# A change to a kernel

A Trainium2 kernel in Tile for eight cores. Each change is traced through the code before it is run; then its result is given, and at the end why.

## The inputs

From the reference program:

~~~python
D_MODEL = 1024
BATCH = 1
SEQ = 512
DEPTH = 1
EPS = 1e-6
GLA_HEADS = 4
GLA_DK = 64
GLA_DV = 128
GLA_GATE_RANK = 16
GLA_TAU = 16.0
GLA_CHUNK = 64
DSA_HEADS = 8
DSA_Q_RANK = 256
DSA_KV_RANK = 128
DSA_HEAD_DIM = 64
DSA_V_DIM = 64
IDX_HEADS = 8
IDX_DIM = 32
DSA_TOPK_MAX = 256
Q_BLOCK = 128
MLSTM_HEADS = 4
MLSTM_DQK = 64
MLSTM_DV = 128
MLSTM_CONV = 4
MLSTM_CHUNK = 64
N_EXPERTS = 64
TOP_K = 6
N_GROUPS = 8
TOPK_GROUPS = 4
EXPERT_FF = 256
SHARED_FF = 256
ROUTED_SCALE = 2.5
TOKEN_BLOCK = 128
GLA_QK = GLA_HEADS * GLA_DK
GLA_V = GLA_HEADS * GLA_DV
DSA_V = DSA_HEADS * DSA_V_DIM
MLSTM_QK = MLSTM_HEADS * MLSTM_DQK
MLSTM_V = MLSTM_HEADS * MLSTM_DV
IN_SIZES = (GLA_QK, GLA_QK, GLA_V, GLA_V, GLA_GATE_RANK,
            DSA_Q_RANK, DSA_KV_RANK, IDX_DIM, IDX_HEADS,
            MLSTM_QK, MLSTM_QK, MLSTM_V, MLSTM_HEADS, MLSTM_HEADS, MLSTM_V,
            3 * D_MODEL)
N_IN = sum(IN_SIZES)
kernel_name = 'hybrid_gla_dsa_mlstm_moe'
~~~

The reference program's inputs, by name, type and shape, before any split over the cores:

~~~text
x: bfloat16 [1, 512, 1024]
c: bfloat16 [1, 1024]
ada_w: bfloat16 [1, 1024, 6144]
ada_b: bfloat16 [1, 6144]
norm_mix: bfloat16 [1, 1024]
norm_ffn: bfloat16 [1, 1024]
w_in: bfloat16 [1, 1024, 6592]
gla_w_a2: bfloat16 [1, 16, 256]
gla_b_a: bfloat16 [1, 256]
gla_norm: bfloat16 [1, 512]
dsa_norm_q: bfloat16 [1, 256]
dsa_norm_kv: bfloat16 [1, 128]
dsa_w_uq: bfloat16 [1, 256, 8, 64]
dsa_w_uk: bfloat16 [1, 128, 8, 64]
dsa_w_uv: bfloat16 [1, 128, 8, 64]
dsa_w_qi: bfloat16 [1, 256, 8, 32]
mlstm_conv: bfloat16 [1, 4, 512]
mlstm_b_i: bfloat16 [1, 4]
mlstm_b_f: bfloat16 [1, 4]
mlstm_norm: bfloat16 [1, 512]
w_up_a: bfloat16 [1, 512, 1024]
w_up_b: bfloat16 [1, 512, 1024]
w_up_c: bfloat16 [1, 512, 1024]
w_o: bfloat16 [1, 1024, 1024]
router_w: bfloat16 [1, 1024, 64]
router_bias: bfloat16 [1, 64]
exp_w_gate: bfloat16 [1, 64, 1024, 256]
exp_w_up: bfloat16 [1, 64, 1024, 256]
exp_w_down: bfloat16 [1, 64, 256, 1024]
sh_w_gate: bfloat16 [1, 1024, 256]
sh_w_up: bfloat16 [1, 1024, 256]
sh_w_down: bfloat16 [1, 256, 1024]
norm_final: bfloat16 [1024]
~~~

## The kernel

This version passes the check below. Parts that the changes do not touch are left out, as marked.

~~~python
import ml_dtypes
import numpy as np
import concourse.bass as bass
import concourse.tile as tile
from concourse import mybir
F32 = mybir.dt.float32
BF = mybir.dt.bfloat16
F16 = mybir.dt.float16
I32 = mybir.dt.int32
ALU = mybir.AluOpType
ACT = mybir.ActivationFunctionType
AX = mybir.AxisListType
GROUPS = [list(range(8))]
NEG = -1.0e30
EPS = 1e-6
_DBG = None
def input_shard_spec():
    all8 = ("core_a", "core_b", "hbm")
    return {
        "ada_w": (None, None, all8),
        "ada_b": (None, all8),
    }
# ... lines 23 to 60 left out
def _core_table():
# ... lines 62 to 65 left out
    for r in range(8):
# ... lines 67 to 73 left out
        R = np.arange(8)
# ... lines 75 to 86 left out
        rows.append(np.concatenate(parts, axis=1))
    return np.stack(rows).astype(np.float32), off, np.stack(poss)
def kernel(tc, ins, outs):
    nc = tc.nc
    V, S, G, T = nc.vector, nc.scalar, nc.gpsimd, nc.tensor
    Q = nc.sync
# ... lines 93 to 99 left out
    for s_ in range(2):
# ... lines 101 to 116 left out
    h2d = nc.dram_tensor("h2d", [512, 1024], BF)
    pid = nc.sync.partition_id()
    def W(name):
        return ins[name]
    from contextlib import ExitStack
    outer = ExitStack()
    with outer:
        P = outer.enter_context(tc.tile_pool(name="persist", bufs=1))
        PS = outer.enter_context(tc.tile_pool(name="psum", bufs=2, space=bass.MemoryType.PSUM))
        PJ = outer.enter_context(tc.tile_pool(name="psumj", bufs=2, space=bass.MemoryType.PSUM))
        PD = outer.enter_context(tc.tile_pool(name="psumd", bufs=4, space=bass.MemoryType.PSUM))
        def ps(dt=F32):
            n = 512 if dt == F32 else 1024
            return PS.tile([128, n], dt, tag="ps", name="ps")
        def pj2(dt=F32):
            return PJ.tile([128, 512], dt, tag="pj", name="pj")
        def pq4(dt=F32):
            n = 512 if dt == F32 else 1024
            return PD.tile([128, n], dt, tag="pd", name="pd")
        def dbg(name, ap):
            if _DBG is not None:
                _DBG(nc, name, ap)
        wst_stack = ExitStack()
        WS = outer.enter_context(tc.tile_pool(name="wstream", bufs=4))
        L_ = outer.enter_context(tc.tile_pool(name="late", bufs=1))
        M_ = wst_stack.enter_context(tc.tile_pool(name="mixer", bufs=1))
        SC = wst_stack.enter_context(tc.tile_pool(name="scratch", bufs=4))
        def scr(shape, dt, name):
            return SC.tile(shape, dt, tag="s2k", name=name)
        def allgather(*pairs):
            with tc.collective(replica_groups=GROUPS, shared_outs=[d for d, _ in pairs], sems=1) as c:
                (recv,) = c.sems
                inc = 0
                for d, s_ in pairs:
                    inc += c.remote_dma_broadcast_einops(d, s_, remote_sem=recv, repeat="R p f -> S p R f")
                c.wait_inc(recv, inc, acquire=[d for d, _ in pairs])
        def alltoall(dst, src_, pat):
            with tc.collective(replica_groups=GROUPS, shared_outs=[dst], sems=1) as c:
                (recv,) = c.sems
                inc = c.remote_dma_broadcast_einops(dst, src_, remote_sem=recv, rearrange=pat)
                c.wait_inc(recv, inc, acquire=[dst])
        ms = ExitStack()
        ET = mybir.EngineType
        ms.enter_context(tc.manual_schedule(engines={ET.PE, ET.Activation, ET.DVE, ET.SP, ET.Pool}))
        rows1 = M_.tile([22, 128], BF, name="rows1")
        identb = P.tile([128, 128], BF, name="identb")
        xn = M_.tile([67, 1024], BF, name="xn")
# ... lines 164 to 170 left out
        def adachunk(i):
            t_ = WS.tile([128, 8, 520], BF, tag="w", name="adaw")
            Q.dma_start(t_[:, :, 0:384], W("ada_w")[0].rearrange("(k p) n -> p k n", p=128)[:, :, i * 384:i * 384 + 384])
            adaw.append(t_)
# ... lines 175 to 178 left out
        def wchunk(c0, c1, after=None):
            t_ = WS.tile([128, 8, 520], BF, tag="w", name="wch")
            if after is not None:
                S.copy(t_[0:1, 0, 0:1], after)
            Q.dma_start(t_[:, :, 0:c1 - c0], win[:, :, c0:c1])
            return t_
        w0 = wchunk(1552, 1976)
        rows = M_.tile([29, 128], BF, name="rows")
# ... lines 187 to 196 left out
        NR = n
        wsm = M_.tile([128, 8, 24], BF, name="wsm")
        wqi = M_.tile([128, 2, 256], BF, name="wqi", tag="wq")
        wa2 = M_.tile([16, 256], BF, name="wa2")
        bif = M_.tile([4, 2], BF, name="bif")
        convw = M_.tile([16, 128], BF, name="convw")
# ... lines 203 to 206 left out
        ctab = P.tile([128, ctab_np.shape[1]], F32, name="ctab")
        ptab = P.tile([128, ptab_np.shape[2]], F32, name="ptab")
        wuk = M_.tile([128, 512], BF, name="wuk")
        wuq = M_.tile([128, 2, 512], BF, name="wuq")
        wuv = M_.tile([128, 512], BF, name="wuv")
        fhb = M_.tile([128, 2, 128], BF, name="fhb")
        posb = M_.tile([2, 512], BF, name="posb")
        slb = M_.tile([2, 4, 128], BF, name="slb")
        def cc_(k):
            o, w = coff[k]
            return ctab[:, o:o + w]
        def pc_(k):
            o, w = poff[k]
            return ptab[:, o:o + w]
        ident = cc_("ident")
        onest = P.tile([128, 128], F32, name="onest")
        G.memset(onest[:], 1.0)
        ones = onest[:]
        z = M_.tile([128, 3, 64], F32, name="z")
        G.memset(z[:, 2, :], 0.0)
        STM = M_.tile([128, 260], F32, name="STM")
        G.memset(STM[:, 258:260], 0.0)
        E = M_.tile([128, 7, 2, 64], F32, name="E")
        G.memset(E[:, 0, :, :], 0.0)
        identh = P.tile([128, 128], F16, name="identh")
        G.tensor_copy(identh[:], identb[:])
        FILL = {}
        def fl(key, t_, c0=0):
            with nc.named_scope("fl." + key):
                for _ in range(FILL.get(key, 0)):
                    T.matmul(t_[:, c0:c0 + 128], identb[:], identb[:], start=True, stop=True)
        def rsqrt(pool, name, src_, w, parts=128, scale=None, eps=EPS):
            va = pool.tile([parts, w], F32, name=name + "_var")
            r = pool.tile([parts, w], F32, name=name + "_r")
            t_ = pool.tile([parts, w], F32, name=name + "_t")
# ... lines 242 to 253 left out
        ssq = M_.tile([67, 1], F32, name="ssq")
        pvt = ps(BF)
        T.transpose(pvt[:, 0:22], rows1[:], identb[0:22, 0:22])
        vec1 = P.tile([128, 22], F32, name="vec1")
        V.tensor_copy(vec1[:], pvt[:, 0:22])
        cst = M_.tile([128, 8], F32, name="cst")
# ... lines 260 to 262 left out
        chl = M_.tile([128, 8, 2], BF, name="chl")
# ... lines 264 to 273 left out
        mod_own = M_.tile([128, 6], F32, name="mod_own")
# ... lines 275 to 281 left out
        mod = P.tile([128, 8, 6], F32, name="mod")
# ... lines 283 to 286 left out
        dg = M_.tile([67, 2, 67], BF, name="dg")
# ... lines 288 to 290 left out
        def pxs(k):
            return pxr[k // 4][:, (k % 4) * 67:(k % 4) * 67 + 67]
# ... lines 293 to 298 left out
        wqd = M_.tile([128, 2, 8, 4, 32], BF, name="wqd", tag="a4")
        A1 = P.tile([128, 8], F32, name="A1")
        V.scalar_tensor_tensor(A1[:], sc1, 1.0, vec1[:, 14:22], op0=ALU.add, op1=ALU.mult)
        h = M_.tile([128, 8, 67], F32, name="h")
        HL = M_.tile([128, 8, 2, 64], BF, name="HL", tag="hl2")
        HH = M_.tile([128, 8, 2, 3], BF, name="HH")
# ... lines 305 to 315 left out
        vec = P.tile([128, 64], F32, name="vec")
# ... lines 317 to 319 left out
        def vv(k):
            o, c = roff[k]
            return vec[:, o:o + c]
        def accT(dst, lhs):
            for k in range(8):
                for hl in range(2):
                    T.matmul(dst, lhs(k), HL[:, k, hl, :], start=(k == 0 and hl == 0), stop=(k == 7 and hl == 1))
        def projA(wt, offs):
            pp = pj2()
            for i, o in enumerate(offs):
                accT(pp[:, i * 64:i * 64 + 64], lambda k, o=o: wt[:, k, o:o + 128])
            return pp
        def projF(wt):
            pp = pj2()
            for i in range(4):
                for k in range(8):
                    T.matmul(pp[:, i * 64:i * 64 + 64], wt[:, k, i * 128:i * 128 + 128], hh16[:, k, :], start=(k == 0), stop=(k == 7))
            return pp
        def projN(dst, wt):
            pp = pj2()
            for k in range(8):
                T.matmul(pp[:], HL[:, k, :, :].rearrange("p a t -> p (a t)"), wt[:, k, 0:512], start=(k == 0), stop=(k == 7))
            lo_ = scr([64, 512], F32, "projlo")
            S.copy(dst, pp[0:64, :])
            S.copy(lo_[:], pp[64:128, :])
            G.tensor_tensor(dst, dst, lo_[:], op=ALU.add)
        def v4(ap):
            return ap.rearrange("p (a t) -> p a t", t=64)
# ... lines 348 to 350 left out
        KKb = M_.tile([128, 64], BF, name="KKb")
# ... lines 352 to 354 left out
        KX = M_.tile([128, 8, 64], BF, name="KX")
# ... lines 356 to 359 left out
        c3h = M_.tile([128, 3, 64], BF, name="c3h")
        c3l = M_.tile([128, 3, 64], BF, name="c3l")
# ... lines 362 to 376 left out
        Qb = M_.tile([128, 512], BF, name="Qb", tag="q1")
        S.copy(Qb[:], pqi[:])
        V.tensor_tensor(Qb[64:128, :], pqi[64:128, :], Qb[64:128, :], op=ALU.subtract)
        wix = M_.tile([128, 4], F32, name="wix")
# ... lines 381 to 386 left out
        ckr = M_.tile([128, 64], F32, name="ckr")
# ... lines 388 to 390 left out
        sq3 = M_.tile([128, 3, 64], F32, name="sq3")
# ... lines 392 to 396 left out
        iacc = M_.tile([128, 512], F32, name="iacc", tag="f2")
        def idx(g):
            pi_ = pq4()
            if g == 0:
                fl("idx0", pi_)
            T.matmul(pi_[:], Qb[:, g * 128:g * 128 + 128], kxv, start=True, stop=True)
            RG = scr([128, 512], F32, "RG")
            S.activation(RG[:], pi_[:], ACT.Relu)
            if g:
                V.scalar_tensor_tensor(iacc[:], RG[:], wix[:, g:g + 1], iacc[:], op0=ALU.mult, op1=ALU.add)
            else:
                V.tensor_scalar(iacc[:], RG[:], wix[:, g:g + 1], None, op0=ALU.mult)
# ... lines 409 to 420 left out
        Iw = M_.tile([128, 256], F32, name="Iw")
# ... lines 422 to 425 left out
        cmm = M_.tile([128, 256], F32, name="cmm")
        G.tensor_scalar(cmm[:], pc_("cmask"), NEG, None, op0=ALU.add)
        ckv = M_.tile([128, 64], F32, name="ckv")
        KVH = M_.tile([128, 8, 64], BF, name="KVH")
        KVL = M_.tile([128, 8, 64], BF, name="KVL")
        rowp = M_.tile([4, 8, 64], F32, name="rowp")
        la = M_.tile([128, 3, 64], F32, name="la")
        lt = M_.tile([128, 3, 64], F32, name="lt")
        cum = M_.tile([128, 3, 64], F32, name="cum")
        dk = M_.tile([128, 2, 64], F32, name="dk")
        qdec = M_.tile([128, 2, 64], F32, name="qdec")
        hh16 = M_.tile([128, 8, 64], F16, name="hh16")
        STG = M_.tile([128, 258], F32, name="STG")
        cg = cum[:, 0:2, :]
        o = {}
        def g_kv():
            o["rqk"] = rqk = M_.tile([128, 128], F32, name="rqk")
            qva = M_.tile([128, 128], F32, name="qva")
            qt = M_.tile([128, 128], F32, name="qt")
# ... lines 445 to 459 left out
        def g_log():
            alrhl = M_.tile([16, 2, 64], BF, name="alrhl")
# ... lines 462 to 492 left out
        def g_topk():
            AB = M_.tile([128, 128], F32, name="AB")
            Iz = M_.tile([128, 256], F32, name="Iz")
# ... lines 496 to 502 left out
            Bt = M_.tile([128, 128], F32, name="Bt")
            V.tensor_copy(Bt[0:64, :], AB[64:128, :])
            V.tensor_copy(Bt[64:128, :], AB[0:64, :])
            mn = M_.tile([128, 136], F32, name="mn")
# ... lines 507 to 509 left out
            thr = M_.tile([128, 4], F32, name="thr")
# ... lines 511 to 514 left out
            cnt = M_.tile([128, 2], F32, name="cnt")
# ... lines 516 to 526 left out
            o["mneg"] = M_.tile([128, 256], BF, name="mneg", tag="q1")
# ... lines 528 to 530 left out
        def g_lat():
# ... lines 532 to 534 left out
            wukT = M_.tile([128, 4, 128], BF, name="wukT", tag="uk")
# ... lines 536 to 543 left out
            qhl = M_.tile([128, 4, 2, 2, 64], BF, name="qhl")
# ... lines 545 to 555 left out
            o["qlh"] = M_.tile([128, 512], BF, name="qlh", tag="wq")
            o["qll"] = M_.tile([128, 512], BF, name="qll")
# ... lines 558 to 562 left out
            o["ckn"] = ckn = M_.tile([128, 2, 4, 128], BF, name="ckn")
# ... lines 564 to 569 left out
        def g_att():
            ckh = KVH[:].rearrange("p r t -> p (r t)")
            ckl = KVL[:].rearrange("p r t -> p (r t)")
            pTs = M_.tile([128, 4, 512], F16, name="pTs", tag="a4")
            sx = M_.tile([128, 4, 4], F32, name="sx")
# ... lines 575 to 591 left out
            for g in range(4):
                pl = pls[g]
                V.tensor_reduce(sx[:, g, 0:1], pl[:], axis=AX.X, op=ALU.max, negate=True)
                pb = M_.tile([128, 512], F16, name="pb", bufs=4)
# ... lines 596 to 621 left out
            olh = M_.tile([128, 512], BF, name="olh", tag="uk")
            oll = M_.tile([128, 512], BF, name="oll")
# ... lines 624 to 632 left out
            o["obhl"] = obhl = M_.tile([128, 4, 2, 64], BF, name="obhl")
# ... lines 634 to 640 left out
        def g_proj():
            cw = M_.tile([128, 4, 4], F32, name="cw")
            pcw = PJ.tile([128, 1024], BF, tag="pj", name="pcw")
# ... lines 644 to 652 left out
            craw = M_.tile([128, 4, 67], F32, name="craw")
            S.copy(craw[:, :, 3:67], v4(pcr[:, 0:256]))
            S.activation(craw[:, :, 0:3], pcr[:, 256:268].rearrange("p (a t) -> p a t", t=3), ACT.Copy, scale=pc_("halo"))
            conv = M_.tile([128, 4, 64], F32, name="conv")
            ctmp = M_.tile([128, 4, 64], F32, name="ctmp")
# ... lines 658 to 669 left out
            o["vc"] = M_.tile([64, 512], F32, name="vc")
# ... lines 671 to 676 left out
            o["qs"] = M_.tile([128, 2, 64], F32, name="qs")
            o["ka"] = M_.tile([128, 2, 64], F32, name="kaT")
# ... lines 679 to 684 left out
            o["va"] = M_.tile([64, 512], F32, name="va")
# ... lines 686 to 688 left out
            gn = M_.tile([128, 8], F32, name="gn")
            S.activation(gn[:], vec[:, roff["gla_norm"][0]:roff["gla_norm"][0] + 8], ACT.Copy, scale=0.5)
            o["gga"] = gga = M_.tile([128, 4, 64], F32, name="gga")
            o["ggc"] = ggc = M_.tile([128, 4, 64], F32, name="ggc")
            gaS = M_.tile([128, 4, 64], F32, name="gaS")
# ... lines 694 to 702 left out
            o["gat"] = gat = M_.tile([128, 24, 64], F32, name="gat")
            for c in range(6):
# ... lines 705 to 708 left out
                else:
                    nm = ("w_up_c", "w_up_a", "w_up_b")[c - 3]
                    t_ = WS.tile([128, 4, 1024], BF, tag="w", name=nm)
# ... lines 712 to 718 left out
                yield
        def state_mm(dst, kn, vsrc, key):
            for i in range(2):
                p_ = ps()
                fl(key + str(i), p_)
                T.matmul(p_[:, 0:256], kn[:, i, :], vsrc[:, i * 256:i * 256 + 256], start=True, stop=True)
                for j in range(2):
                    S.copy(dst[64 * j:64 * j + 64, i * 128:i * 128 + 128], p_[64 * j:64 * j + 64, j * 128:j * 128 + 128])
        def g_ml():
# ... lines 728 to 731 left out
            o["aw"] = aw = M_.tile([64, 2, 4], F32, name="aw")
            S.copy(aw[:], pa[0:64, 0:8].rearrange("p (a b) -> p a b", b=4))
            yield
            qkc = M_.tile([128, 4, 64], F32, name="qkc")
# ... lines 736 to 739 left out
            o["qcm"] = qcm = M_.tile([128, 2, 2, 64], F32, name="qcm")
# ... lines 741 to 747 left out
            kws = M_.tile([64, 4, 64], F32, name="kws")
# ... lines 749 to 757 left out
            o["STMA"] = STMA = M_.tile([128, 8, 260], F32, name="STMA", tag="stma")
            allgather((STMA[:], STM[:]))
            yield
        def g_gla():
            G.tensor_tensor(dk[:], dk[:], o["ka"][:], op=ALU.mult)
            yield
            kdn = M_.tile([64, 2, 128], F32, name="kdn")
# ... lines 765 to 771 left out
            o["STGA"] = STGA = M_.tile([128, 8, 258], F32, name="STGA")
            allgather((STGA[:], STG[:]))
            yield
        def g_glai():
# ... lines 776 to 786 left out
            KE = M_.tile([128, 7, 2, 64], F32, name="KE")
            EM = M_.tile([128, 7, 2, 64], F32, name="EM")
            o["qdm"] = qdm = M_.tile([128, 2, 2, 64], F32, name="qdm")
# ... lines 790 to 798 left out
            o["PG"] = PG = M_.tile([64, 4, 64], F32, name="PG")
# ... lines 800 to 811 left out
        SS = None
        nst = M_.tile([128, 2], F32, name="nst")
        wM = M_.tile([128, 2, 8], F32, name="wM")
        wG = M_.tile([128, 2, 8], F32, name="wG")
        def g_cml():
            STMA = o["STMA"]
            tri = pc_("tri").rearrange("p (a b) -> p a b", b=8)
            mt = M_.tile([4, 8, 8], F32, name="mt")
            mr = M_.tile([4, 40], F32, name="mr")
# ... lines 821 to 834 left out
            o["rexp"] = rexp = M_.tile([4, 3, 4, 64], F32, name="rexp")
# ... lines 836 to 845 left out
            o["SS"] = SS = M_.tile([128, 2, 2, 128], F32, name="SS", tag="f2")
            nt = M_.tile([128, 2, 8], F32, name="nt")
            V.tensor_tensor(nt[:], wM[:], STMA[:, :, 256:258].rearrange("p r a -> p a r"), op=ALU.mult)
            V.tensor_reduce(nst[:], nt[:], axis=AX.X, op=ALU.add)
            pd_ = M_.tile([128, 7, 2, 128], F32, name="pd1", tag="pd")
# ... lines 851 to 855 left out
        def g_cgl():
            STGA = o["STGA"]
            SS = o["SS"]
            tri = pc_("tri").rearrange("p (a b) -> p a b", b=8)
            tg = M_.tile([128, 2, 8, 8], F32, name="tg")
# ... lines 861 to 866 left out
            pd_ = M_.tile([128, 7, 2, 128], F32, name="pd0", tag="pd")
# ... lines 868 to 872 left out
        def head_out(key, name, pnum, gg, add_den):
            sqn = M_.tile([128, 256], F32, name=name + "_sq")
# ... lines 875 to 883 left out
            else:
                dsum = M_.tile([128, 2], F32, name=name + "_ds")
                V.tensor_tensor(dsum[:], pst[:, 0:2], add_den, op=ALU.add)
                r = rsqrt(M_, name, dsum[:], 2, eps=1e-37)
            dgr = M_.tile([128, 2, 128], F32, name=name + "_dg")
# ... lines 889 to 895 left out
            tt_ = M_.tile([128, 256], F32, name=name + "_tt")
            V.tensor_tensor(tt_[:], pR[:, 0:256], gg[:].rearrange("p a t -> p (a t)"), op=ALU.mult)
            V.tensor_tensor(tt_[:], tt_[:], pnum[:, 0:256], op=ALU.mult)
            o[key] = hl_ = M_.tile([128, 4, 2, 64], BF, name=name + "_hl")
# ... lines 900 to 903 left out
        def g_mout():
# ... lines 905 to 910 left out
            Wm = M_.tile([64, 4, 64], F32, name="Wm")
# ... lines 912 to 924 left out
            enm = M_.tile([128, 2], F32, name="enm")
            S.activation(enm[:], psc[:, 256:258], ACT.Exp)
            qcw = M_.tile([128, 256], F32, name="qcw")
            V.tensor_tensor(qcw[:], qcm[:].rearrange("p i j t -> p (i j t)"), wie[:], op=ALU.mult)
            PM = M_.tile([64, 4, 64], F32, name="PM")
# ... lines 930 to 942 left out
            dn = M_.tile([128, 2], F32, name="dn")
# ... lines 944 to 948 left out
        def g_gout():
            po = pq4()
            fl("o1", po)
            va, PG, SS, qdm = o["va"], o["PG"], o["SS"], o["qdm"]
            for hh in range(4):
                T.matmul(po[:, hh * 64:hh * 64 + 64], va[:, hh * 128:hh * 128 + 128], PG[:, hh, :], start=True, stop=False)
                T.matmul(po[:, hh * 64:hh * 64 + 64], SS[:, 0, hh // 2, :], qdm[:, hh // 2, hh % 2, :], start=False, stop=True)
            yield
            yield from head_out("oahl", "oar", po, o["gga"], None)
        mix = M_.tile([128, 8, 64], F32, name="mix")
        def g_up():
            for bi, (nm, key, gsec) in enumerate((("w_up_c", "ochl", 2), ("w_up_a", "oahl", 0))):
                wt = o[nm]
                hl_ = o[key]
                for hf in range(2):
# ... lines 964 to 975 left out
                    if bi:
                        V.tensor_tensor(mix[:, sl_, :], mix[:, sl_, :], dst, op=ALU.add)
                    yield
        xT = P.tile([128, 8, 64], F32, name="xT")
        g1h = P.tile([128, 8], F32, name="g1h")
        A2 = P.tile([128, 8], F32, name="A2")
        def g_misc():
            pxt = ps()
            for k in range(8):
                T.matmul(pxt[:, k * 64:k * 64 + 64], xn[0:64, k * 128:k * 128 + 128], identb[0:64, 0:64], start=True, stop=True)
            S.copy(xT[:], v4(pxt[:]))
            G.tensor_scalar(g1h[:], g1, 0.5, None, op0=ALU.mult)
            G.tensor_scalar(A2[:], sc2, 1.0, None, op0=ALU.add)
            G.tensor_tensor(A2[:], A2[:], vv("norm_ffn"), op=ALU.mult)
            yield
        gens = dict(T=g_topk(), Z=g_log(), K=g_kv(), L=g_lat(), A=g_att(), P=g_proj(), M=g_ml(), G=g_gla(), I=g_glai(),
                    m=g_cml(), g=g_cgl(), O=g_mout(), o=g_gout(), U=g_up(), X=g_misc())
        def emit(seq):
            for ch in seq.split():
                nrep = 1
                if ch[0].isdigit():
                    nrep, ch = int(ch[:-1]), ch[-1]
                for _ in range(nrep):
                    next(gens[ch])
        emit("K Z T T Z T T T P T T L Z T T P Z T M I T T M P I L G T P M L T M T G T A T G T P m A A P A A A I P A m I A g m g A O I g O A I P P I O o O O o O o P P o O P X o U U U U")
        wos = []
        for hf in range(2):
            wo = WS.tile([128, 8, 512], BF, tag="w", name="wo")
            Q.dma_start(wo[:], W("w_o")[0].rearrange("(k p) n -> p k n", p=128)[:, :, hf * 512:hf * 512 + 512])
            wos.append(wo)
        rw = L_.tile([128, 8, 64], BF, name="rw")
        Q.dma_start(rw[:], W("router_w")[0].rearrange("(k p) n -> p k n", p=128))
        rbb = L_.tile([64, 64], BF, name="rbb")
        Q.dma_start(rbb[:], W("router_bias")[0:1, :].broadcast_to([64, 64]))
        mt = L_.tile([128, 28], F32, name="mt")
# ... lines 1011 to 1014 left out
        def mine(src_, i):
            return src_[bass.ds(pid, 1), i, :, :, :].rearrange("o p k n -> p (o k) n")
        ews = []
        for i in range(2):
            t_ = WS.tile([128, 8, 520], BF, tag="w", name="ewt")
            Q.dma_start(t_[:, :, 0:256], mine(wgs, i))
            Q.dma_start(t_[:, :, 256:512], mine(wus, i))
            ews.append(t_)
        shgu = WS.tile([128, 8, 520], BF, tag="w", name="shgu")
        wt, obhl, gat = o["w_up_b"], o["obhl"], o["gat"]
        mixhl = M_.tile([128, 8, 2, 64], BF, name="mixhl", tag="hl2")
        for hf in range(2):
# ... lines 1027 to 1038 left out
            S.copy(mixhl[:, sl_, 0, :], mix[:, sl_, :])
            V.tensor_tensor(mixhl[:, sl_, 1, :], mix[:, sl_, :], mixhl[:, sl_, 0, :], op=ALU.subtract)
        x2 = P.tile([128, 8, 64], F32, name="x2")
        sq2 = scr([128, 8, 64], F32, "sq2")
# ... lines 1043 to 1045 left out
        for hf in range(2):
            pu = pq4()
            fl("wo%d" % hf, pu)
            pus.append(pu)
            for i in range(4):
                for k in range(8):
# ... lines 1052 to 1054 left out
        for hf in range(2):
# ... lines 1056 to 1064 left out
            V.tensor_tensor(xa[:, sl_, :], x2[:, sl_, :], A2[:, sl_].unsqueeze(2).to_broadcast([128, 4, 64]), op=ALU.mult)
        dbg("x2", x2[:].rearrange("p a b -> p (a b)"))
        r2 = rsqrt(M_, "r2", pr2[:, 0:64], 64, 128, 1.0 / 1024)
        h2h = P.tile([128, 8, 64], BF, name="h2h")
        h2l = L_.tile([128, 8, 64], BF, name="h2l")
        for hf in range(2):
            sl_ = slice(4 * hf, 4 * hf + 4)
            V.tensor_tensor(xa[:, sl_, :], xa[:, sl_, :], r2[:].unsqueeze(1).to_broadcast([128, 4, 64]), op=ALU.mult)
            for k in range(4 * hf, 4 * hf + 4):
                if hf == 0:
                    S.activation(h2h[:, k, :], xa[:, k, :], ACT.Identity, bias=sh2[:, k:k + 1])
                else:
                    V.tensor_scalar(h2h[:, k, :], xa[:, k, :], sh2[:, k:k + 1], None, op0=ALU.add)
        H2 = P.tile([128, 8, 8, 64], BF, name="H2")
        gsend = P.tile([128, 64], BF, name="gsend")
        ghi = P.tile([128, 64], BF, name="ghi")
        GT = P.tile([128, 8, 64], BF, name="GT")
# ... lines 1082 to 1085 left out
        hts_ = WS.tile([128, 8, 520], BF, tag="w", name="hts")
# ... lines 1087 to 1090 left out
        H2f = H2[:].rearrange("p r k t -> p r (k t)")
        moe_x = ExitStack()
        cc1 = moe_x.enter_context(tc.collective(replica_groups=GROUPS, shared_outs=[H2f, h2d[:], GT[:]], sems=3))
        if True:
            sem1, sem2, sem3 = cc1.sems
            inc1 = cc1.remote_dma_broadcast_einops(H2f, h2h[:].rearrange("p k t -> p (k t)"), remote_sem=sem1, repeat="R p f -> S p R f")
            inc2 = cc1.remote_dma_broadcast_einops(h2d[:].rearrange("(r t) (a b) -> r t a b", t=64, a=2), hts, remote_sem=sem2,
                                                 repeat="R t a b -> S R t a b")
            cc1.wait_inc(sem1, inc1, acquire=[H2f])
            cc1.wait_inc(sem2, inc2, acquire=[h2d[:]])
        for k in range(8):
            V.scalar_tensor_tensor(h2l[:, k, :], xa[:, k, :], sh2[:, k:k + 1], h2h[:, k, :], op0=ALU.add, op1=ALU.subtract)
        wst_stack.close()
        x_stack = ExitStack()
        X2 = x_stack.enter_context(tc.tile_pool(name="moe", bufs=1, reuse_waits="tile"))
        b_stack = ExitStack()
        X = b_stack.enter_context(tc.tile_pool(name="blocks", bufs=1, reuse_waits="tile"))
        EW = X.tile([128, 6, 8, 512], BF, name="EW")
        WD = X.tile([128, 6, 2, 1024], BF, name="WD")
        def ewload(i):
            Q.dma_start(EW[:, i, :, 0:256], mine(wgs, i + 2))
            Q.dma_start(EW[:, i, :, 256:512], mine(wus, i + 2))
        ewload(0)
        V.tensor_copy(EW[0:1, 1, 0, 0:1], h2l[0:1, 7, 0:1])
        QG = X.tile([7, 2, 512], F16, name="QG")
# ... lines 1116 to 1121 left out
        sc_ = L_.tile([64, 64], F32, name="sc_")
        S.activation(sc_[:], prt[0:64, 0:64], ACT.Exp, scale=-1.0)
        V.tensor_scalar(sc_[:], sc_[:], 1.0, None, op0=ALU.add)
        V.reciprocal(sc_[:], sc_[:])
        sel = L_.tile([64, 64], F32, name="sel")
        V.tensor_tensor(sel[:], sc_[:], rbb[:], op=ALU.add)
        g8 = L_.tile([64, 8, 8], F32, name="g8")
        for g in range(8):
            V.max(g8[:, g, :], sel[:, 8 * g:8 * g + 8])
        gsc = L_.tile([64, 24], F32, name="gsc")
# ... lines 1132 to 1137 left out
        t8 = L_.tile([64, 16], F32, name="t8")
        V.max(t8[:, 0:8], sel[:])
        gtd = L_.tile([64, 2, 64], F32, name="gtd")
        gts = gtd[:, 0, :]
        V.scalar_tensor_tensor(gts, sel[:], t8[:, 5:6], sc_[:], op0=ALU.is_ge, op1=ALU.mult, accum_out=t8[:, 8:9])
        V.reciprocal(t8[:, 9:10], t8[:, 8:9])
        V.tensor_scalar(gts, gts, t8[:, 9:10], 2.5, op0=ALU.mult, op1=ALU.mult)
        dbg("gts", gts)
        V.tensor_copy(gtd[:, 1, :], gts)
        def gate_exchange():
            pgt = ps()
            T.transpose(pgt[:, 0:64], gtd[:].rearrange("p a e -> p (a e)"), ident[0:64, 0:64])
            V.tensor_copy(ghi[:], pgt[:, 0:64])
            V.tensor_copy(gsend[0:64, :], ghi[0:64, :])
            V.tensor_tensor(gsend[64:128, :], pgt[64:128, 0:64], ghi[64:128, :], op=ALU.subtract)
            inc3 = cc1.remote_dma_broadcast_einops(GT[:], gsend[:], remote_sem=sem3, repeat="R p f -> S p R f")
            cc1.wait_inc(sem3, inc3, acquire=[GT[:]])
            moe_x.close()
        def more():
            S.copy(EW[0:1, 2, 0, 0:1], gsend[0:1, 0:1])
            for i in range(2, 6):
                ewload(i)
        def wload(i, b):
            G.tensor_copy(WD[0:1, i, 0, 0:1], idis[b][0:1, 0:1])
            Q.dma_start(WD[:, i, :, :], mine(wds, i + 2))
        def late():
# ... lines 1164 to 1166 left out
            shd_ = WS.tile([128, 8, 520], BF, tag="w", name="shd")
            wdd_ = WS.tile([128, 8, 520], BF, tag="w", name="wdd")
# ... lines 1169 to 1172 left out
            for i in range(2):
                for f in range(2):
                    Q.dma_start(wdd[:, i, f, :, :], W("exp_w_down")[0].rearrange("(i c) (k p) (h n) -> c i p k h n", c=8, p=128, h=2)
                                [bass.ds(pid, 1), i, :, f, :, :].rearrange("o p h n -> p (o h) n"))
            return shd, wdd
        AT = X2.tile([128, 2, 2, 512], BF, name="AT")
        sgs = {}
        WARM = {"h": 4}
        def warm(key, t_):
            for _ in range(WARM.get(key, 0)):
                T.matmul(t_[:], identb[:], H2[:, :, 0, :], start=True, stop=True)
        def ffn(e, f, part, *mid, at=3, later=False):
# ... lines 1185 to 1188 left out
            for k in range(8):
                T.matmul(pg[:], wt_[:, k, 256 * part + f * 128:256 * part + f * 128 + 128], H2[:, :, k, :], start=(k == 0), stop=(k == 7))
                if k == at:
                    for m in mid:
                        m()
            if part == 0:
                sg = X.tile([128, 512], F32, name="sg", tag="sg", bufs=4)
                S.activation(sg[:], pg[:], ACT.Silu)
                sgs[e, f] = sg
            else:
                def times():
                    V.tensor_tensor(sgs[e, f][:], sgs[e, f][:], pg[:], op=ALU.mult)
                if later:
                    return times
                times()
        selb = X.tile([128, 2, 128], BF, name="selb")
        G.tensor_copy(selb[:], pc_("selE")[:, 0:2].unsqueeze(2).to_broadcast([128, 2, 128]))
        selS = X.tile([128, 6], BF, name="selS")
        G.tensor_copy(selS[:], pc_("selE")[:, 2:8])
        def gating(e):
            pgb = ps()
            T.matmul(pgb[:], selb[:, e, :], GTf, start=True, stop=True)
            for f in range(2):
                V.tensor_tensor(AT[:, e, f, :], sgs.pop((e, f))[:], pgb[:], op=ALU.mult)
        msk = X.tile([6, 512], F32, name="msk")
        cum = X.tile([6, 512], F32, name="cum")
        sm = X.tile([6, 16], F32, name="sm")
        eq = X.tile([6, 8], F32, name="eq")
        eqh = X.tile([6, 8], F16, name="eqh")
        eqb = X.tile([7, 8, 128], F16, name="eqb")
        G.memset(eqb[:].rearrange("p b s -> p (b s)"), 1.0)
        ei = X.tile([1, 9], I32, name="ei")
        GI = X2.tile([128, 8, 512], BF, name="GI")
        YB = X2.tile([128, 8, 1024], BF, name="YB")
        nblk, base = sm[:, 4:5], sm[:, 5:6]
        def count():
            pgo = ps()
            T.matmul(pgo[0:6, :], selS[:], GTf, start=True, stop=True)
            V.tensor_single_scalar(msk[:], pgo[0:6, :], 0.0, op=ALU.is_gt)
            S.copy(QG[0:6, 1, :], pgo[0:6, :])
            V.tensor_tensor_scan(cum[:], msk[:], msk[:], 0.0, op0=ALU.add, op1=ALU.max)
            V.tensor_scalar(sm[:, 0:4], mt[0:6, 16:20], cum[:, 511:512], None, op0=ALU.is_lt)
            V.tensor_reduce(nblk, sm[:, 0:4], axis=AX.X, op=ALU.add)
        def place():
            pb = ps()
            T.matmul(pb[0:6, 0:1], mt[0:6, 20:26], nblk, start=True, stop=True)
            V.tensor_copy(base, pb[0:6, 0:1])
            V.tensor_scalar(sm[:, 6:7], base, 128.0, None, op0=ALU.mult)
            V.scalar_tensor_tensor(QG[0:6, 0, :], cum[:], sm[:, 6:7], msk[:], op0=ALU.add, op1=ALU.mult)
            V.tensor_tensor(sm[:, 7:8], base, nblk, op=ALU.add)
            V.tensor_scalar(sm[:, 8:16], mt[0:6, 8:16], base, None, op0=ALU.is_ge)
            V.scalar_tensor_tensor(eq[:], mt[0:6, 8:16], sm[:, 7:8], sm[:, 8:16], op0=ALU.is_lt, op1=ALU.mult)
            V.tensor_copy(eqb[0:6, :, :], eq[:].unsqueeze(2).to_broadcast([6, 8, 128]))
        def which():
            pe = ps()
            T.matmul(pe[0:1, 0:8], mt[0:6, 26:27], eq[:], start=True, stop=True)
            T.matmul(pe[0:1, 8:9], mt[0:6, 27:28], nblk, start=True, stop=True)
            V.tensor_copy(ei[:], pe[0:1, 0:9])
        xb2 = X2.tile([128, 8, 64], F32, name="xb2")
        def shared():
            psh = ps()
            for m in range(4):
                for k in range(8):
                    T.matmul(psh[:, m * 64:m * 64 + 64], shgu[:, k, m * 128:m * 128 + 128], h2h[:, k, :],
                             start=(k == 0), stop=(k == 7))
            shs = X.tile([128, 128], F32, name="shs")
            S.activation(shs[:], psh[:, 0:128], ACT.Silu)
            sha = X.tile([128, 2, 64], BF, name="sha")
            V.tensor_tensor(sha[:].rearrange("p a t -> p (a t)"), shs[:], psh[:, 128:256], op=ALU.mult)
            return sha
        def shared2(sha):
            psd = ps()
            for m in range(8):
                for k in range(2):
                    T.matmul(psd[:, m * 64:m * 64 + 64], shd[:, k, m // 4, (m % 4) * 128:(m % 4) * 128 + 128], sha[:, k, :], start=(k == 0), stop=(k == 1))
            for m in range(8):
                V.scalar_tensor_tensor(xb2[:, m, :], psd[:, m * 64:m * 64 + 64], g2[:, m:m + 1], x2[:, m, :], op0=ALU.mult, op1=ALU.add)
        xgs = {}
        idis = {}
        def spread(b):
# ... lines 1269 to 1273 left out
            junk = X.tile([128, 512], F32, name="junk", tag="junk", bufs=1)
            val = X.tile([128, 2], F32, name="val", tag="val", bufs=4)
            idi = X.tile([128, 1], I32, name="idi", tag="idi", bufs=8)
            sbc = X.tile([128, 512], F16, name="sbc", tag="sbc", bufs=3)
# ... lines 1278 to 1281 left out
            xg = X.tile([128, 1024], BF, name="xg", tag="xg", bufs=8)
# ... lines 1283 to 1287 left out
        WHY = "position of one of the six experts, a sum over a one-hot column"
        def stA(b):
            pxs_ = [PJ.tile([128, 1024], BF, tag="pj", name="pxt") for _ in range(2)]
            xg = xgs.pop(b)
            for k in range(8):
                T.transpose(pxs_[k // 4][:, (k % 4) * 128:(k % 4) * 128 + 128], xg[:, k * 128:k * 128 + 128], identb[:])
            xa_ = X.tile([128, 512], BF, name="xta", tag="xta", bufs=2)
            xb_ = X.tile([128, 512], BF, name="xtb", tag="xtb", bufs=2)
            S.copy(xa_[:], pxs_[0][:, 0:512])
            V.tensor_copy(xb_[:], pxs_[1][:, 0:512])
            st["x", b] = xa_, xb_
        def load(b):
            st["e", b] = nc.values_load(ei[0:1, b:b + 1], engines=[ET.PE], min_val=0, max_val=5, skip_runtime_bounds_check_because=WHY)
        def stB(b):
            if b:
                load(b)
            e = st["e", b]
            xt = st.pop(("x", b))
            pa = pq4()
            warm("b%d" % b, pa)
            for k in range(8):
                T.matmul(pa[:], xt[k // 4][:, (k % 4) * 128:(k % 4) * 128 + 128], EW[:, bass.ds(e, 1), k, :].rearrange("p o n -> p (o n)"),
                         start=(k == 0), stop=(k == 7))
            act(b, pa, None)
        def act(b, pa, gate):
            sg = X.tile([128, 256], F32, name="sgb", tag="sgb", bufs=2)
            S.activation(sg[:], pa[:, 0:256], ACT.Silu)
            ab = X.tile([128, 256], BF, name="ab", tag="ab", bufs=2)
            if gate is None:
                V.tensor_tensor(ab[:], sg[:], pa[:, 256:512], op=ALU.mult)
            else:
                V.scalar_tensor_tensor(ab[:], sg[:], gate, pa[:, 256:512], op0=ALU.mult, op1=ALU.mult)
            st["a", b] = ab
        def stC(b):
            ab = st.pop(("a", b))
            pt = ps(BF)
            for f in range(2):
                T.transpose(pt[:, f * 128:f * 128 + 128], ab[:, f * 128:f * 128 + 128], identb[:])
            at = X.tile([128, 256], BF, name="at", tag="at", bufs=2)
            V.tensor_copy(at[:], pt[:, 0:256])
            st["t", b] = at
        def stD(b):
            at = st.pop(("t", b))
            e = st.pop(("e", b))
            for hf in range(2):
# ... lines 1333 to 1339 left out
                if hf:
                    V.tensor_copy(YB[:, b, 512:1024], py[:])
                else:
                    S.copy(YB[:, b, 0:512], py[:])
        def crowded():
            gtk = X.tile([128, 4, 6], F32, name="gtk")
# ... lines 1346 to 1351 left out
            with tc.For_i(0, 4, 1) as j:
                pys = [pj2(), pj2()]
                xt = X.tile([128, 1024], BF, name="xt", tag="xg", bufs=8)
                V.tensor_copy(xt[:].rearrange("p (k r t) -> p k r t", k=8, r=2),
                              H2[:, bass.ds(j * 2, 2), :, :].rearrange("p r k t -> p k r t"))
                gj = X.tile([128, 6], F32, name="gj")
                V.tensor_copy(gj[:], gtk[:, bass.ds(j, 1), :].rearrange("p o e -> p (o e)"))
                for hf in range(2):
                    T.matmul(pys[hf][:], GI[:, 7, 0:128], H2[:, :, 0, :], start=True, stop=False)
                with tc.For_i(0, 6, 1) as e:
                    pa = pq4()
                    for k in range(8):
# ... lines 1364 to 1388 left out
        wload(0, 0)
        ffn(1, 1, 0, lambda: spread(1))
        wload(1, 1)
        wload(2, 1)
        ffn(1, 1, 1, lambda: spread(2), lambda: load(0))
        wload(3, 2)
        wload(4, 2)
# ... lines 1396 to 1422 left out
        nb = nc.values_load(ei[0:1, 8:9], engines=[ET.PE, ET.Activation, ET.DVE, ET.Pool, ET.SP], min_val=0, max_val=24,
                            skip_runtime_bounds_check_because="six experts of at most four blocks each")
        with tc.If(nb > 8):
            crowded()
        b_stack.close()
        X = x_stack.enter_context(tc.tile_pool(name="tail", bufs=1, reuse_waits="tile"))
        nfd = X.tile([128, 8, 128], F32, name="nfd")
        for m in range(8):
            G.tensor_scalar(nfd[:, m, :], ident, vv("norm_final")[:, m:m + 1], None, op0=ALU.mult)
        on = X.tile([64, 1024], BF, name="on")
        OA = [X.tile([64, 8, 512], BF, name="OA%d" % i) for i in range(2)]
        yt = X.tile([128, 8, 64], F32, name="yt")
        ysq = X.tile([128, 8, 64], F32, name="ysq")
        pss = pj2()
        pts = [PJ.tile([128, 512], F32, tag="pj", name="ptr")]
        epst = X.tile([64, 1], F32, name="epst")
        V.memset(epst[:], EPS)
        r3 = X.tile([64, 1], F32, name="r3")
        S.activation(r3[:], epst[:], ACT.Sqrt)
        pieces = [(0, 2), (2, 4), (4, 6), (6, 7), (7, 8)]
        YRs = []
        def down(a, b, mid=None):
            Y = X.tile([128, b - a, 512], BF, name="Y", tag="Y%d" % (b - a), bufs=2)
            for d in range(a, b):
                py = pq4()
                for e in range(2):
                    for f in range(2):
                        T.matmul(py[:], wdd[:, e, f, d // 4, (d % 4) * 128:(d % 4) * 128 + 128], AT[:, e, f, :],
                                 start=(e == 0 and f == 0), stop=False)
                if mid and d == a:
                    mid()
                for b_ in range(8):
                    T.matmul(py[:], YB[:, b_, d * 128:d * 128 + 128], GI[:, b_, :], start=False, stop=(b_ == 7))
                S.copy(Y[:, d - a, :], py[:])
            YR = X.tile([128, 8, b - a, 64], BF, name="YR", tag="YR%d" % (b - a), bufs=2)
            alltoall(YR[:], Y[:].rearrange("p a (s t) -> p a s t", t=64), "R p a S t -> S p R a t")
            YRs.append(YR)
        def reduce_a(i):
            a, b = pieces[i]
            n_ = (b - a) * 64
            pr = ps()
            for r in range(8):
                T.matmul(pr[:, 0:n_], identb[:], YRs[i][:, r, :, :].rearrange("p a t -> p (a t)"), start=(r == 0), stop=(r == 7))
            for d in range(a, b):
                V.scalar_tensor_tensor(yt[:, d, :], pr[:, (d - a) * 64:(d - a) * 64 + 64], g2[:, d:d + 1], xb2[:, d, :],
                                       op0=ALU.mult, op1=ALU.add)
            S.activation(ysq[:, a:b, :], yt[:, a:b, :], ACT.Square)
        def reduce_b(i):
            a, b = pieces[i]
            for d in range(a, b):
                if d == 4:
                    pts.append(pq4())
                T.matmul(pts[d // 4][0:64, (d % 4) * 128:(d % 4) * 128 + 128], yt[:, d, :], nfd[:, d, :], start=True, stop=True)
            for d in range(a, b):
                T.matmul(pss[0:64, 0:1], ysq[:, d, :], ones[:, 0:1], start=(d == 0), stop=(d == 7))
        np_ = len(pieces)
        for i, (a, b) in enumerate(pieces):
            down(a, b, (lambda i=i: reduce_b(i - 2)) if i > 1 else None)
            if i:
                reduce_a(i - 1)
        reduce_b(np_ - 2)
        reduce_a(np_ - 1)
        reduce_b(np_ - 1)
        dbg("yt", yt[:].rearrange("p a b -> p (a b)"))
        S.activation(r3[:], pss[0:64, 0:1], ACT.Sqrt, bias=epst[:], scale=1.0 / 1024)
        V.reciprocal(r3[:], r3[:])
        outv = out[0].rearrange("(r t) d -> t r d", t=64)
        S.activation(on[:, 0:512], pts[0][0:64, :], ACT.Copy, scale=r3[:])
        V.tensor_scalar(on[:, 512:1024], pts[1][0:64, :], r3[:], None, op0=ALU.mult)
        with tc.collective(replica_groups=GROUPS, shared_outs=[OA[0][:], OA[1][:]], sems=2) as cc2:
            incs = []
            for i in range(2):
                incs.append(cc2.remote_dma_broadcast_einops(OA[i][:], on[:, i * 512:i * 512 + 512], remote_sem=cc2.sems[i],
                                                            repeat="R p f -> S p R f"))
            for i in range(2):
                cc2.wait_inc(cc2.sems[i], incs[i], acquire=[OA[i][:]])
        for i in range(2):
            Q.dma_start(outv[:, :, i * 512:i * 512 + 512], OA[i][:])
        ms.close()
        x_stack.close()
~~~

## The check

Each version is built for the chip and then run in the instruction-level simulator with its race detector on. The run must end, and the outputs must be finite and agree with the reference within bounds. A version can fail by a data race, a semaphore race, a deadlock, NaN or inf, wrong values, a read of memory that it has not written, or a refusal by the build. The simulator fills memory that was never written with NaN and refuses most reads of bytes that still belong to an earlier tile. Tile gives a tile its slot at its first write; tiles of one tag take their slots in the order in which the code first writes them, while other ready work may be reordered; a deadlock over slots is found when the kernel is built. The race detector takes semaphore waits and drains, with what follows from them, as order. Queue order serves between TensorE's matmuls and transposes, except in the row-tile case below; on another engine it does not order a compute instruction's write after an earlier compute instruction's read, whatever the distance. It also counts as data races, when nothing orders them, two engines on one PSUM bank and 32-partition quadrant, reads included; two matmuls from different row tiles of one tiling mode into one bank and quadrant; and two Pool instructions in which different Q7 cores both read or both write the same 16 partitions, the cores being counted from each operand's start partition. A wait on an engine's compute instruction covers its earlier compute instructions. Most reads of SBUF or PSUM bytes last written under another tensor's name are refused, padding included.

## Change 1, to the kernel above

~~~diff
--- before.py
+++ after.py
@@ -1429,19 +1429,35 @@
         nfd = X.tile([128, 8, 128], F32, name="nfd")
         for m in range(8):
             G.tensor_scalar(nfd[:, m, :], ident, vv("norm_final")[:, m:m + 1], None, op0=ALU.mult)
-        on = X.tile([64, 1024], BF, name="on")
-        OA = [X.tile([64, 8, 512], BF, name="OA%d" % i) for i in range(2)]
+        cuts = [(0, 4), (4, 6), (6, 8)]
+        ons = [X.tile([64, (b - a) * 128 + 2 * (b == 8)], BF, name="on%d" % a) for a, b in cuts]
+        OA = X.tile([64, 8, 1026], BF, name="OA")
+        r3 = ons[2][:, 256:258].bitcast(F32)
         yt = X.tile([128, 8, 64], F32, name="yt")
         ysq = X.tile([128, 8, 64], F32, name="ysq")
         pss = pj2()
         pts = [PJ.tile([128, 512], F32, tag="pj", name="ptr")]
         epst = X.tile([64, 1], F32, name="epst")
         V.memset(epst[:], EPS)
-        r3 = X.tile([64, 1], F32, name="r3")
-        S.activation(r3[:], epst[:], ACT.Sqrt)
+        epsw = X.tile([64, 1], F32, name="epsw")
+        S.activation(epsw[:], epst[:], ACT.Sqrt)
         pieces = [(0, 2), (2, 4), (4, 6), (6, 7), (7, 8)]
-        YRs = []
-        def down(a, b, mid=None):
+        YRs = [X.tile([128, 8, b - a, 64], BF, name="YR%d" % a) for a, b in pieces]
+        tail_x = ExitStack()
+        cc2 = tail_x.enter_context(tc.collective(replica_groups=GROUPS, shared_outs=[OA[:]] + [y_[:] for y_ in YRs],
+                                                 sems=len(pieces) + len(cuts)))
+        def gather(i):
+            a, b = cuts[i]
+            pt_ = pts[a // 4][0:64, a % 4 * 128:a % 4 * 128 + (b - a) * 128]
+            V.tensor_copy(ons[i][:, 0:(b - a) * 128], pt_)
+            if b == 8:
+                S.activation(epsw[:], pss[0:64, 0:1], ACT.Sqrt, bias=epst[:], scale=1.0 / 1024)
+                V.reciprocal(r3, epsw[:])
+            sem = cc2.sems[len(pieces) + i]
+            dst = OA[:, :, a * 128:a * 128 + ons[i].shape[1]]
+            n_ = cc2.remote_dma_broadcast_einops(dst, ons[i][:], remote_sem=sem, repeat="R p f -> S p R f")
+            return lambda: cc2.wait_inc(sem, n_, acquire=[dst])
+        def down(i, a, b, mid=None):
             Y = X.tile([128, b - a, 512], BF, name="Y", tag="Y%d" % (b - a), bufs=2)
             for d in range(a, b):
                 py = pq4()
@@ -1454,9 +1470,10 @@
                 for b_ in range(8):
                     T.matmul(py[:], YB[:, b_, d * 128:d * 128 + 128], GI[:, b_, :], start=False, stop=(b_ == 7))
                 S.copy(Y[:, d - a, :], py[:])
-            YR = X.tile([128, 8, b - a, 64], BF, name="YR", tag="YR%d" % (b - a), bufs=2)
-            alltoall(YR[:], Y[:].rearrange("p a (s t) -> p a s t", t=64), "R p a S t -> S p R a t")
-            YRs.append(YR)
+            sem = cc2.sems[i]
+            n_ = cc2.remote_dma_broadcast_einops(YRs[i][:], Y[:].rearrange("p a (s t) -> p a s t", t=64), remote_sem=sem,
+                                                 rearrange="R p a S t -> S p R a t")
+            cc2.wait_inc(sem, n_, acquire=[YRs[i][:]])
         def reduce_a(i):
             a, b = pieces[i]
             n_ = (b - a) * 64
@@ -1475,28 +1492,30 @@
                 T.matmul(pts[d // 4][0:64, (d % 4) * 128:(d % 4) * 128 + 128], yt[:, d, :], nfd[:, d, :], start=True, stop=True)
             for d in range(a, b):
                 T.matmul(pss[0:64, 0:1], ysq[:, d, :], ones[:, 0:1], start=(d == 0), stop=(d == 7))
-        np_ = len(pieces)
+        waits = []
+        def mid(i):
+            reduce_b(i)
+            if i:
+                waits.append(gather(i - 1))
         for i, (a, b) in enumerate(pieces):
-            down(a, b, (lambda i=i: reduce_b(i - 2)) if i > 1 else None)
+            down(i, a, b, (lambda i=i: mid(i - 2)) if i > 1 else None)
             if i:
                 reduce_a(i - 1)
-        reduce_b(np_ - 2)
-        reduce_a(np_ - 1)
-        reduce_b(np_ - 1)
-        dbg("yt", yt[:].rearrange("p a b -> p (a b)"))
-        S.activation(r3[:], pss[0:64, 0:1], ACT.Sqrt, bias=epst[:], scale=1.0 / 1024)
-        V.reciprocal(r3[:], r3[:])
+        reduce_b(3)
+        reduce_a(4)
+        reduce_b(4)
+        waits.append(gather(2))
+        for w in waits:
+            w()
+        tail_x.close()
         outv = out[0].rearrange("(r t) d -> t r d", t=64)
-        S.activation(on[:, 0:512], pts[0][0:64, :], ACT.Copy, scale=r3[:])
-        V.tensor_scalar(on[:, 512:1024], pts[1][0:64, :], r3[:], None, op0=ALU.mult)
-        with tc.collective(replica_groups=GROUPS, shared_outs=[OA[0][:], OA[1][:]], sems=2) as cc2:
-            incs = []
-            for i in range(2):
-                incs.append(cc2.remote_dma_broadcast_einops(OA[i][:], on[:, i * 512:i * 512 + 512], remote_sem=cc2.sems[i],
-                                                            repeat="R p f -> S p R f"))
-            for i in range(2):
-                cc2.wait_inc(cc2.sems[i], incs[i], acquire=[OA[i][:]])
-        for i in range(2):
-            Q.dma_start(outv[:, :, i * 512:i * 512 + 512], OA[i][:])
+        for r in range(8):
+            o_, s_ = OA[:, r, 0:1024], OA[:, r, 1024:1026].bitcast(F32)
+            if r in (3, 7):
+                S.activation(o_, o_, ACT.Copy, scale=s_)
+            else:
+                V.tensor_scalar(o_, o_, s_, None, op0=ALU.mult)
+            if r % 4 == 3:
+                Q.dma_start(outv[:, r - 3:r + 1, :], OA[:, r - 3:r + 1, 0:1024])
         ms.close()
         x_stack.close()
~~~

### Trace

1. The diff, hunk by hunk.
   - Tail setup: `on` becomes `ons`, three BF tiles 512, 256 and 258 wide. `OA` becomes one BF tile [64, 8, 1026]. `r3` becomes an F32 view of `ons[2][:, 256:258]`. `epsw` takes the Sqrt warm-up. Five `YR` tiles are made up front. `cc2` opens early with 5 + 3 = 8 semaphores. `gather` is new.
   - `down`: gains index `i` and uses `cc2.sems[i]` in place of its own collective.
   - Loop and ending: `mid` runs `reduce_b` and then `gather`. The three OA waits come last. Scaling moves behind the exchange, in place on `OA`, and two DMAs store it.

2. Do the loop indices agree with the data?
   - Trips i=0 and 1 have no mid. Trip i=2 runs `mid(0)`, which is `reduce_b(0)` alone.
   - Trip i=3 runs `reduce_b(1)`, completing d=0..3, then `gather(0)` reads `pts[0][0:64, 0:512]`.
   - Trip i=4 runs `reduce_b(2)`, d=4,5, where `pts.append(pq4())` creates `pts[1]`; `gather(1)` then reads `pts[1][0:64, 0:256]`.
   - After the loop, `reduce_b(3)` writes columns 256:384, `reduce_b(4)` writes 384:512, and `gather(2)` reads 256:512.
   - Every read follows its matmuls. The parameter `mid` shadows the function only inside `down`; the lambda finds the outer one.

3. Does the early PSUM read collide? The copy in `gather(1)` reads the bank that `reduce_b(3)` writes later. The Trainium skill's PSUM page says two engines on one bank and quadrant collide whatever the columns. Here both accesses name the tile `pts[1]`, so Tile tracks them and makes the later matmul wait for the copy. `reduce_b(3)` has `start=True`, which clears bits but not data, and columns 0:256 have no open group. `pss` keeps its own bank and its one accumulation over d=0..7.

4. Can PSUM slots lock?
   - PJ has two slots, held by `pts[0]` and `pss` as before.
   - PD has four. In down(4) one `py` is live when `pts[1]` is first written, and no `pd` tile comes after.
   - No later request waits on `pts[1]`.

5. Do the exchanges form a cycle?
   - `gather(0)` needs `reduce_b(1)`, which needs `reduce_a(1)`, which needs the wait on sem 1. That wait is emitted in down(1), two trips earlier.
   - `gather(1)` needs the wait on sem 2, emitted before down(3).
   - `gather(2)` needs sem 4, whose wait ends down(4).
   - All cores run the same order, so each wait depends only on earlier sends.
   - Inside `cc2` each of the 8 semaphores has one broadcast and one wait, so another of `cc2`'s exchanges cannot meet a wait.

6. Is `Y` still safe with `cc2` open? Tag `Y2` has two buffers and three users: pieces 0, 1 and 2. `S.copy` into the third must follow the first send's reads. Previously each `alltoall` closed first; that close is gone. The send names `Y[:]` as its source, so it is an accessor on which the slot's release depends. How a remote send's local completion is counted inside an open collective is not printed, so this stays a residual risk and not a finding.

7. Shapes and space.
   - `dst` for the cuts is columns 0:512, 512:768 and 768:768+258=1026: disjoint, covering the whole row.
   - OA is 16416 bytes against 16384; the YRs total 8192 against 6144; `ons` total 2052 against 2048. EW alone freed 49152 bytes in the closed pool, so space is no issue.
   - `acquire=[dst]` names a part of the shared `OA[:]`; the printed lines show no rule on that.

8. Are the bitcasts aligned and written?
   - `r3` starts at byte 512 of its row. `OA[:, r, 1024:1026]` starts at r*2052 + 2048, divisible by 4.
   - `V.tensor_copy` writes `ons[2]` columns 0:256, and `V.reciprocal(r3, epsw[:])` writes 256:258 before the send reads all 258. No byte is unwritten.
   - `epsw` is written from `pss` after `reduce_b(4)`, then read.

9. Are the in-place scalings sound? `V.tensor_scalar(o_, o_, s_, ...)` reads and writes the same elements exactly, so no partial overlap arises. ScalarE has r=3 and 7, VectorE the rest, on disjoint bytes. The scalar belongs to source core r and token t, matching row `OA[t, r]`. Rounding to BF before and after scaling adds about one half-ulp of bf16, a small change. The DMA at r=3 covers rows 0:4 and the one at r=7 covers 4:8.

10. What does the send of `ons[2]` see in columns 256 and 257?
    - The tile is BF and the source `ons[i][:]` is a BF view, as is `dst`. The two columns hold the halves of an fp32 reciprocal.
    - The high half is an ordinary bf16 number. The low half is 16 mantissa bits, and read as bf16 it is NaN or inf when bits 14 to 7 are all ones.
    - For unstructured mantissas that is 1 pattern in 256. There are 64 tokens per core and 512 in all, so about two such elements are expected; the chance of none is (255/256)^512, near 13 percent.

11. Is that harmless? Arithmetically yes: a plain copy with equal dtypes moves bytes, and `s_` reads them as F32 again, so the output would be finite. But the simulator marks unwritten memory by NaN, and a NaN on the way is itself a failure. A finiteness test on the broadcast's BF data would meet these elements. Every other operand of this exchange holds real bf16 values. No line closes this: neither the send nor `OA` is viewed as F32 or integer there.

12. Weighing. Order, slots, banks, shapes and alignment close on the printed lines. What remains is the raw fp32 scale carried as two BF elements, very likely giving NaN or inf patterns in `ons[2]` and `OA`, followed by the `Y` reuse inside an open collective and the partial acquire. Whether a copy's elements are tested for finiteness is not shown, so a pass stays quite possible. The forecast leans narrowly towards a NaN or inf met in the last broadcast.

Verdict before the run: it produces NaN or inf (chance of passing: 47 in 100).

### Result

The version produced NaN or inf.

~~~text
concourse.bass_interp.WorkerFailure: Worker process crashed during simulation: 5 (exit code 1), 6 (exit code 1)
Worker 5 raised bass_rust.NonfiniteError: on6_3052 has 1 nan elements, 0.006056201550387597%
(The other workers' errors are in this exception's `raised`, and on stderr.)
~~~

## Trying a fix

Step 10 found this fault. `on6_3052` is `ons[2]`, 64 by 258 BF: one NaN in 16512 elements is the printed percentage, so a raw half of `r3`'s fp32 fits. The repair tried here sends ordinary bf16 numbers and keeps nearly all the precision: a rounded scale plus its remainder.

~~~diff
--- before.py
+++ after.py
@@ -1433,5 +1433,5 @@
         ons = [X.tile([64, (b - a) * 128 + 2 * (b == 8)], BF, name="on%d" % a) for a, b in cuts]
         OA = X.tile([64, 8, 1026], BF, name="OA")
-        r3 = ons[2][:, 256:258].bitcast(F32)
+        r3 = X.tile([64, 1], F32, name="r3")
         yt = X.tile([128, 8, 64], F32, name="yt")
         ysq = X.tile([128, 8, 64], F32, name="ysq")
@@ -1453,5 +1453,7 @@
             if b == 8:
                 S.activation(epsw[:], pss[0:64, 0:1], ACT.Sqrt, bias=epst[:], scale=1.0 / 1024)
-                V.reciprocal(r3, epsw[:])
+                V.reciprocal(r3[:], epsw[:])
+                V.tensor_copy(ons[i][:, 256:257], r3[:])
+                V.tensor_tensor(ons[i][:, 257:258], r3[:], ons[i][:, 256:257], op=ALU.subtract)
             sem = cc2.sems[len(pieces) + i]
             dst = OA[:, :, a * 128:a * 128 + ons[i].shape[1]]
@@ -1510,6 +1512,8 @@
         tail_x.close()
         outv = out[0].rearrange("(r t) d -> t r d", t=64)
+        rs = X.tile([64, 8, 1], F32, name="rs")
+        V.tensor_tensor(rs[:], OA[:, :, 1024:1025], OA[:, :, 1025:1026], op=ALU.add)
         for r in range(8):
-            o_, s_ = OA[:, r, 0:1024], OA[:, r, 1024:1026].bitcast(F32)
+            o_, s_ = OA[:, r, 0:1024], rs[:, r, :]
             if r in (3, 7):
                 S.activation(o_, o_, ACT.Copy, scale=s_)
~~~

Both carried columns become finite bf16 values whose fp32 sum restores the reciprocal to about 2^-17, far inside the rounding of the output. `rs` reads columns that the last `acquire` covers, and adds 32 bytes per partition. The message came before the scalings and stores, so a race there, or over the partial acquires in one `OA`, may still have been hidden. A pass is likelier than not. Chance of passing: 80 in 100.

The patched version passed the check.

The run confirms that scales sent as bf16 rounding and remainder pass; the patched version was not run on a chip. The patch cures the fault: no raw fp32 half travels in `ons[2]` or `OA`. The early broadcasts and late scaling stay. It gives up a little precision in the scale, and adds a `V.tensor_copy` and a `V.tensor_tensor` before the last send and one `V.tensor_tensor` before the scalings. The doubts over `Y` reuse and partial acquires did not become failures in this run.

## Why change 1 failed

The deciding rule is the check's: NaN or inf fails a version, and the result shows that this reaches a tile's elements on the way, not only the outputs. A 16-bit half of an fp32 number is NaN as bf16 when its bits 14 to 7 are all ones and its low seven bits are not all zero.

Before the change `r3` was an F32 tile of its own, applied before the exchange, so `on` carried only scaled bf16 values.

On a chip the same-dtype transfer of bf16 here would move the bytes unchanged, the Trainium skill's DMA page listing a cast for differing dtypes and for a float32r destination, so only the checker objects.

The trace in hindsight. The forecast was right. Step 10 decided it, by asking what columns 256 and 257 look like as BF, and step 11 joined that to the check's rule on NaN. The counts hold: (255/256)^512 is about 13 percent, and the YR tiles total 8192 bytes against 6144. Step 12 left open whether a copy's elements are tested for finiteness; the result shows that those of `ons[2]` were. Step 6 (`Y` reuse inside the open collective) and step 7 (`acquire=[dst]` on part of `OA`) left doubts; the patched version keeps those lines unchanged and passed, so the check accepts them.

To carry over. When a change packs fp32 bits into a bf16 tile to ride along in a transfer, check what each 16-bit half reads as in bf16, because this check can refuse a NaN or inf among the tile's elements even where the bytes would only be copied.
